# A change to a kernel

A Trainium2 kernel in raw Bass. Each change is traced through the code before it is run; then its result is given, and at the end why.

## The inputs

From the reference program:

~~~python
D_MODEL = 1024
BATCH = 1
SEQ = 512
DEPTH = 2
DEC_BATCH = 8
DEC_SEQ = 8
PAST_LEN = 2048
PAGE_SIZE = 128
N_MIXERS = 2
N_ATTN_LAYERS = (DEPTH + N_MIXERS - 1) // N_MIXERS
N_REC_LAYERS = DEPTH // N_MIXERS
N_HEADS = 16
QK_NOPE = 64
QK_ROPE = 32
V_HEAD = 64
Q_LORA = 512
KV_LORA = 256
ROPE_THETA = 10000.0
SOFTMAX_SCALE = (QK_NOPE + QK_ROPE) ** -0.5
Q_BLOCK = 128
LRU_WIDTH = D_MODEL
N_LRU_BLOCKS = 8
LRU_BLOCK = LRU_WIDTH // N_LRU_BLOCKS
LRU_C = 8.0
REC_CONV_W = 4
D_FF = 3 * D_MODEL
FFN_CONV_W = 3
EPS = 1e-6
kernel_name = "hybrid_mla_rglru_convffn_step"
~~~

The reference program's inputs, by name, type and shape:

~~~text
x_prompt: float32 [1, 512, 1024]
x_sample: float32 [8, 8, 1024]
cache_ckv: float32 [1, 160, 128, 256]
cache_krope: float32 [1, 160, 128, 32]
page_table: int32 [8, 16]
state_lru_h: float32 [1, 8, 1024]
state_lru_conv: float32 [1, 8, 3, 1024]
state_ffn_conv: float32 [2, 8, 2, 3072]
norm_mix: float32 [2, 1024]
norm_ffn: float32 [2, 1024]
attn_w_down: float32 [1, 1024, 800]
attn_g_q_lora: float32 [1, 512]
attn_w_uq: float32 [1, 512, 1536]
attn_g_kv_lora: float32 [1, 256]
attn_g_qn: float32 [1, 64]
attn_g_qr: float32 [1, 32]
attn_g_kn: float32 [1, 64]
attn_g_kr: float32 [1, 32]
attn_w_uk: float32 [1, 256, 16, 64]
attn_w_uv: float32 [1, 256, 16, 64]
attn_w_o: float32 [1, 1024, 1024]
rec_w_in: float32 [1, 1024, 2048]
rec_conv_w: float32 [1, 4, 1024]
rec_conv_b: float32 [1, 1024]
rec_w_a: float32 [1, 8, 128, 128]
rec_b_a: float32 [1, 8, 128]
rec_w_i: float32 [1, 8, 128, 128]
rec_b_i: float32 [1, 8, 128]
rec_lambda: float32 [1, 1024]
rec_w_out: float32 [1, 1024, 1024]
ffn_w_up: float32 [2, 1024, 6144]
ffn_conv_w: float32 [2, 3, 3072]
ffn_conv_b: float32 [2, 3072]
ffn_w_down: float32 [2, 3072, 1024]
~~~

## The kernel

This version passes the check below. Parts that the changes do not touch are left out, as marked.

~~~python
from contextlib import ExitStack
import concourse.bass as bass
from concourse import mybir
F32 = mybir.dt.float32
F32R = mybir.dt.float32r
I32 = mybir.dt.int32
BF16 = mybir.dt.bfloat16
ALU = mybir.AluOpType
ACT = mybir.ActivationFunctionType
AX = mybir.AxisListType
P = 128
D = 1024
DC = D // P
TP, NB, TS = 512, 8, 8
TN = NB * TS
T = TP + TN
HT = T // 2
NH, DN, DR, DV = 16, 64, 32, 64
QL, KL = 512, 256
HQ = NH * TS
PAGES, PAGE = 16, 128
SEQ_BLOCKS = PAGES + 1
# ... lines 23 to 35 left out
DOWN0, UQ0, UK0, UV0, WO0 = 0, 7, 12, 15, 17
UQ_TILE = [UQ0 + p // 2 if p < 10 else UK0 + 2 for p in range(12)]
UQ_CHUNK = [0, 8, 1, 2, 9, 3, 10, 4, 5, 11, 6, 7]
UQ_ACC = [7, 8, 9, 10, 11, 13, 15, 16, 17, 18, 20, 22]
OUT_ACC, UK_ACC = {4: 12, 5: 14}, {9: 19, 10: 21}
AOFF = 23 - WO0
FFN0 = WO0 + 8
# ... lines 43 to 47 left out
RING, LEAD = 4, 2
R0, R1, XN, AP_ = 0, 9216, 17280, 26496
ARENA = 35136
A_UK, A_CKV, A_OT, A_V, A_QC, A_P = 0, 5120, 8576, 13184, XN, AP_
# ... lines 52 to 56 left out
def build(nc, I, O):
    with ExitStack() as ctx:
        def sb(name, shape, dt=F32):
            return ctx.enter_context(nc.sbuf_tensor(name, shape, dt))
        def sem(name):
            return ctx.enter_context(nc.semaphore(name))
        xT = sb("xT", [P, DC, T])
        raw_at = nc.sbuf_base
        raw = sb("raw", [P, RING, 1024])
        wlo = nc.alloc_sbuf_tensor_at("wlo", [P, RING, 1024], F32R, offset=raw_at)
        whi = sb("whi", [P, RING, 1024], F32R)
        cst_at = nc.sbuf_base
        cst = sb("cst", [P, C_ALL])
        arena_at = nc.sbuf_base
        arena = sb("arena", [P, ARENA])
        rpar = sb("rpar", [P, DC, R_ALL])
# ... lines 73 to 79 stand in the diff
        mask16 = sb("mask16", [P, 2, P], BF16)
        ps = ctx.enter_context(nc.psum_tensor("ps", [P, 8, 512], F32))
        def area(off, *dims, dt=F32):
            n = 1
            for d in dims:
                n *= d
            if dt is F32:
                v = arena[:, off:off + n]
            else:
                v = nc.alloc_sbuf_tensor_at(f"split_{off}_{n}", [P, n], dt, offset=arena_at + 4 * off)[:]
            if len(dims) == 2:
                return v.rearrange("p (a b) -> p a b", a=dims[0])
            if len(dims) == 3:
                return v.rearrange("p (a b c) -> p a b c", a=dims[0], b=dims[1])
            if len(dims) == 4:
                return v.rearrange("p (a b c d) -> p a b c d", a=dims[0], b=dims[1], c=dims[2])
            return v
        def f32(v):
            return v.bitcast(F32)
# ... lines 99 to 108 left out
        nmask = cst[0:TN, C_NM:C_NM + TN]
# ... lines 110 to 122 left out
        def load_tile(sp, t, src, it=0):
            if t >= RING:
                sp.wait_ge(w_used, t - RING + 1 + 4 * it)
            if t == UK0 + 1 + RING:
                sp.wait_ge(w_lo, UK0 + 2)
            sp.dma_start(raw[:, t % RING, :].rearrange("p (k n) -> p k n", n=P), src).then_inc(w_loaded[t % 4], 16)
# ... lines 129 to 133 left out
        def split_hi_half(act, t, h):
# ... lines 135 to 138 left out
            ins = act.copy(whi[:, t % RING, c], raw[:, t % RING, c])
            if h:
                ins.then_inc(w_hi, 1)
        def split_lo_half(pool, t, h):
# ... lines 143 to 145 left out
            ins = pool.tensor_tensor(wlo[:, t % RING, c], raw[:, t % RING, c], f32(whi[:, t % RING, c]), ALU.subtract)
            ins.then_inc(w_lo if h else w_lh, 1)
        def split_lo(pool, t, it=0):
            pool.wait_ge(w_hi, t + 1 + 4 * it)
            pool.tensor_tensor(wlo[:, t % RING, :], raw[:, t % RING, :], f32(whi[:, t % RING, :]),
                               ALU.subtract).then_inc(w_lo, 1)
        def split_lo_twice(pool, t):
            pool.wait_ge(w_hi, t + 1)
            for c in (slice(0, 512), slice(512, 1024)):
                ins = pool.tensor_tensor(wlo[:, t % RING, c], raw[:, t % RING, c], f32(whi[:, t % RING, c]), ALU.subtract)
            ins.then_inc(w_lo, 1)
# ... lines 157 to 209 left out
        class Chain:
            def __init__(self, eng, s, base=0):
                self.eng, self.s, self.n = eng, s, base
            def __call__(self, ins):
                ins.then_inc(self.s, 1)
# ... lines 215 to 233 left out
        def norm_chunk_dve(dve, i, c):
            dve.wait_ge(n_hi, DC * i + c + 1)
            dve.scalar_tensor_tensor(out=xn_lo[:, c, :], in0=xT[:, c, :], scalar=gain(i, c),
                                     in1=f32(xn_hi[:, c, :]), op0=ALU.mult, op1=ALU.subtract).then_inc(n_lo, 1)
# ... lines 238 to 272 left out
        def load_x(sp, i):
            if i < 4:
                sp.dma_start(xin[:, i, :], I["x_prompt"][0, i * P:(i + 1) * P, :]).then_inc(s_x[i], 16)
            else:
                sp.dma_start(xin[0:TN, 4, :], I["x_sample"].rearrange("b t d -> (b t) d")).then_inc(s_x[4], 16)
# ... lines 278 to 320 left out
        def input_sums(pe):
            pe.wait_ge(xt_ev, 3)
            for i in range(XTOK):
                n = P if i < 4 else TN
# ... lines 325 to 328 left out
        def input_squares(act):
            for i in range(XTOK):
                n = P if i < 4 else TN
# ... lines 332 to 336 left out
        def input_root(act):
            act.wait_ge(n_ss, 1)
            act.activation(rs[0][:, 0:TP], ps[:, 6, :], ACT.Ln, bias=EPS, scale=1.0 / D)
            act.activation(rs[0][:, TP:T], ps[:, 7, 0:TN], ACT.Ln, bias=EPS, scale=1.0 / D).then_inc(n_ln, 1)
            act.wait_ge(n_ln, 1)
            act.activation(rs[0], rs[0], ACT.Exp, scale=-0.5).then_inc(n_rs, 1)
        def keep_inputs(dve):
            for i in range(XTOK):
                n = P if i < 4 else TN
# ... lines 346 to 350 left out
                src = ps[:, b:b + 2, :].rearrange("p a (c t) -> p (a c) t", t=P) if i < 4 else \
                    ps[:, b, :].rearrange("p (c t) -> p c t", t=TN)
# ... lines 353 to 357 left out
            dve.wait_ge(xt_ev, XTOK)
            for c in range(DC):
                norm_chunk_dve(dve, 0, c)
        def keep_gains(dve):
# ... lines 362 to 368 stand in the diff
        dq = area(A_P + 4608, 4, T)
        cq_hi = area(A_P, 4, T, dt=F32R)
        cq_lo = area(A_P + 2304, 4, T, dt=F32R)
        ckv = area(A_CKV, 2, T)
# ... lines 373 to 375 left out
        onat = area(A_OT + 2304, 5, KL + DR)
        d_sq, d_ss, d_ln, d_rs = sem("d_sq"), sem("d_ss"), sem("d_ln"), sem("d_rs")
# ... lines 378 to 382 left out
        def down_src(t):
            n0 = min(t * P, QL + KL + DR - P)
# ... lines 385 to 387 left out
        def down_sum(pe, c):
            src, bank, added = d_total[c]
            pe.wait_ge(d_ac, added)
            if c == 6:
                pe.wait_ge(d_sq, 7)
                pe.wait_ge(d_ln, 1)
            n = P if c < 6 else DR
            ones_product(pe, bank, ones[0:n, 0:n], src[0:n, :], n=n).then_inc(d_ss, 1)
        def down_add(pool, c):
            pool.wait_ge(d_sq, c + 1)
# ... lines 398 to 401 left out
        def first_tiles(pe):
            wh = [whi[:, t, :].rearrange("p (k n) -> p k n", n=P) for t in range(2)]
            wl = [wlo[:, t, :].rearrange("p (k n) -> p k n", n=P) for t in range(2)]
# ... lines 405 to 435 left out
        def key_rotate(pe):
            pe.wait_ge(kr_n, 1)
            pe.wait_ge(d_ln, 3)
# ... lines 439 to 454 left out
        def down_act(act):
            for t in range(7):
# ... lines 457 to 461 left out
                act.activation(d_square[t][0:n, :], down_dst(t), ACT.Square).then_inc(d_sq, 1)
                if t == 4:
                    act.wait_ge(d_ss, 1)
# ... lines 465 to 467 left out
            act.wait_ge(d_ss, 2)
            inverse_root(act, two(rs[2]), pair(2), KL, d_ln, d_rs, 2)
        def rope_root(act):
            act.wait_ge(d_ss, 3)
            inverse_root(act, two(krw[0:DR, 3, :]), pair(3)[0:DR], DR, d_ln, d_rs, 3)
        def down_scale(dve, c):
            k = G_Q + c if c < 4 else G_KV + c - 4
            dve.wait_ge(d_rs, 1 if c < 4 else 2)
            dve.wait_ge(d_sq, c + 1)
            dve.scalar_tensor_tensor(out=down_dst(c), in0=down_dst(c), scalar=smallg[:, k:k + 1],
                                     in1=rs[1 if c < 4 else 2], op0=ALU.mult, op1=ALU.mult).then_inc(d_f, 1)
        def down_low(dve, c):
            dve.wait_ge(d_hi, c + 1)
            hi, lo = (cq_hi[:, c, :], cq_lo[:, c, :]) if c < 4 else (ckv_hi[:, c - 4, :], ckv_lo[:, c - 4, :])
            dve.tensor_tensor(lo, down_dst(c), f32(hi), ALU.subtract).then_inc(d_lo, 1)
# ... lines 483 to 510 left out
        def rope_key(dve):
            dve.wait_ge(d_rs, 3)
# ... lines 513 to 522 left out
        def rows_kept(act, a, g):
            act.wait_ge(on_ps, g + 1)
            b = 2 * (a % 2)
            act.copy(onat[:, 2 * g:2 * g + 2, :], ps[:, b:b + 2, 0:KL + DR]).then_inc(acc_free[a % 2], 1)
        def down_store(sp):
            sp.wait_ge(acc_free[0], OUT_ACC[5] // 2 + 1)
            sp.dma_start(O["ckv_prompt"][0, 0].rearrange("(i p) c -> p i c", p=P), onat[:, 0:4, 0:KL]).then_inc(s_onat, 16)
# ... lines 530 to 532 left out
            sp.dma_start(O["ckv_sample"][0].rearrange("b t c -> (b t) c"), onat[0:TN, 4, 0:KL]).then_inc(s_onat, 16)
# ... lines 534 to 569 left out
        def uk_low(pool, k):
# ... lines 571 to 573 left out
            pool.tensor_tensor(uk[:, 1, k, 896:1152], raw[:, t % RING, 768:1024], f32(uk[:, 0, k, 896:1152]),
                               ALU.subtract).then_inc(w_lo, 1)
# ... lines 576 to 590 left out
        def uq_sum(pe, p):
            pe.wait_ge(u_sq, p + 1)
            if p == 0:
                pe.wait_ge(s_cst, 16)
                pe.wait_ge(d_ln, 2)
# ... lines 596 to 633 left out
        def uq_act(act):
            for p in range(12):
# ... lines 636 to 639 left out
                if p == 0:
                    act.wait_ge(d_ss, 3)
# ... lines 642 to 671 left out
        def uq_finish(dve, p):
# ... lines 673 to 675 left out
            if c < 8:
                for k in range(2):
                    r = slice(DN * k, DN * k + DN)
                    ins = dve.scalar_tensor_tensor(out=qc[0:DN, 2 * c + k, :], in0=qraw[r, p % 2, :],
                                                   scalar=smallg[r, G_QNS:G_QNS + 1], in1=rs[p % 2][r, :],
                                                   op0=ALU.mult, op1=ALU.mult)
                ins.then_inc(u_f, 1)
# ... lines 683 to 697 left out
        def uq_place(eng, q):
            r = ROPES.index(q)
            eng.wait_ge(u_ch, 3 * r + 2)
            for k in range(4):
                part = slice(DR * k, DR * k + DR)
                ins = eng.tensor_tensor(qc[DN:DN + DR, 4 * (UQ_CHUNK[q] - 8) + k, :], qt[0][part, :], qt[1][part, :], ALU.add)
            ins.then_inc(u_ch, 1)
# ... lines 705 to 734 left out
        def value_block(pe, i):
# ... lines 736 to 748 left out
            for k in range(2):
                hi, lo = whi[:, (UV0 + k) % RING, col], wlo[:, (UV0 + k) % RING, col]
# ... lines 751 to 768 left out
        def values_pe(pe):
# ... lines 770 to 782 left out
            pe.transpose(ps[0:n, 0, KL:KL + DR], krw_rope[:, TP:T], ident[0:DR, 0:DR]).then_inc(on_ps, 1)
# ... lines 784 to 791 left out
        def values_dve(dve):
            key_evacuate(dve, 0)
            uq_done(dve, 11)
            for odd in range(2):
                pick = lambda v: v.rearrange("p (h o) t -> p h o t", o=2)[:, :, odd, :]
                ins = dve.tensor_scalar(pick(qs[DN * odd:DN * odd + DN, :, :]), pick(qc[0:DN, :, TP:T]),
                                        smallg[0:DN, G_KN:G_KN + 1], None, ALU.mult)
            ins.then_inc(qs_ok, 1)
            value_kept(dve, dve.tensor_copy, 2, v_dve)
            value_kept(dve, dve.tensor_copy, 3, v_dve)
            for k in range(4):
                ins = dve.tensor_copy(kcat[DN:DN + DR, k, :], krw_rope[:, :])
            ins.then_inc(k_rope, 1)
# ... lines 805 to 808 left out
            dve.tensor_copy(onat[0:TN, 4, :], ps[0:TN, 0, 0:KL + DR]).then_inc(on_ev, 1)
# ... lines 810 to 814 left out
            for j in range(4):
                dve.wait_ge(qa_hi, j + 1)
                dve.tensor_tensor(head_turn(qabs[1], j), ps[:, QA_BANK[j], :].rearrange("p (h b t) -> p b h t", h=8, b=NB),
                                  f32(head_turn(qabs[0], j)), ALU.subtract).then_inc(qa_lo, 1)
# ... lines 819 to 838 left out
        p_s, p_max, p_exp, p_inv, p_ok, p_t, p_tev, p_o, p_oev, p_n, p_nev = (
            sem("p_s"), sem("p_max"), sem("p_exp"), sem("p_inv"), sem("p_ok"), sem("p_t"), sem("p_tev"),
            sem("p_o"), sem("p_oev"), sem("p_n"), sem("p_nev"))
# ... lines 842 to 867 left out
        def key_norm(dve, j):
# ... lines 869 to 871 left out
            for k in range(2):
                r = slice(DN * k, DN * k + DN)
                ins = dve.scalar_tensor_tensor(out=kcat[0:DN, (2 * j + k) % 4, :], in0=kflat[j][r, :],
                                               scalar=smallg[r, G_KN:G_KN + 1], in1=rs[0][r, :],
                                               op0=ALU.mult, op1=ALU.mult)
            ins.then_inc(k_cat, 1)
# ... lines 878 to 900 left out
        def attend(pe, heads):
# ... lines 902 to 904 left out
            for kb in range(4):
                for h in heads:
# ... lines 907 to 909 left out
                    if kb == 3:
                        mm.then_inc(p_o, 1)
        LAG = 3
        def prompt_pe(pe):
# ... lines 914 to 937 left out
            attend(pe, [NH - 1])
        def prompt_act(act):
            for u in range(UNITS + LAG):
# ... lines 941 to 950 left out
                if u >= LAG:
# ... lines 952 to 954 left out
                    if qb == 0 and h >= 4:
                        act.wait_ge(p_o, h - 3)
# ... lines 957 to 960 left out
        def prompt_dve(dve):
            for u in range(UNITS + 1):
# ... lines 963 to 978 left out
                if u < UNITS:
                    if u % 8 == 1 and h // 2 < 7:
                        key_evacuate(dve, h // 2 + 1)
                    if (u == 5 or u % 8 == 4 and u > 4) and h // 2 < 7:
                        key_norm(dve, h // 2 + 1)
                    if u % 8 == 7 and u >= 15:
                        outputs(dve, u // 8 - 1)
# ... lines 986 to 992 stand in the diff
        def outputs(dve, j):
            dve.wait_ge(p_o, 2 * j + 2)
            if j == 0:
                dve.wait_ge(s_onat, 64)
            dve.tensor_copy(oT[:, j, 0:TP], ps[:, 6, :]).then_inc(p_oev, 1)
        def new_block(dve, g):
            dve.wait_ge(p_n, 8 * g + 8)
            for b in range(NB):
                ins = dve.tensor_tensor(snew[0:TN, b, g * 64:(g + 1) * 64].rearrange("p (h t) -> p h t", h=8),
                                        ps[0:TN, 7, :].rearrange("p (h b t) -> p b h t", h=8, b=NB)[:, b],
                                        nmask[:, b * TS:(b + 1) * TS].unsqueeze(1).to_broadcast([TN, 8, TS]), ALU.add)
            ins.then_inc(p_nev, 1)
        cpg = area(A_QC, 2 * PAGES, 260)
        s_all = [area(A_P + i * SEQ_BLOCKS * HQ, SEQ_BLOCKS, HQ) for i in range(2)]
        a_sb = [area(A_P + 2 * SEQ_BLOCKS * HQ + i * 512, 4, HQ) for i in range(2)]
        sqk = area(A_P + 2 * SEQ_BLOCKS * HQ + 1024, 2, 1024)
        ctxT = area(A_CKV, 2, NH, TN)
        ct_hi = area(A_CKV + 2048, 5, P, dt=F32R)
        ct_lo = area(A_CKV + 2048 + 5 * P, 5, P, dt=F32R)
        krp = sb("krp", [P, 8, DR])
        krT = sb("krT", [3 * DR, 2, P], F32R)
        qr_s = sb("qr_s", [3 * DR, 2, HQ], F32R)
        ssq = sb("ssq", [P, 2, 4 * NH])
        cx = area(A_V, KL)
        mx = area(A_V + 256, P)
        dg = area(A_V + 384, P)
        run = area(A_V + 512, 2 * P)
        mb = area(A_V + 768, P)
        x_run = sem("x_run")
# ... lines 1022 to 1027 stand in the diff
            sem("t_ps"), sem("t_hi"), sem("t_lo"), sem("kb_mm"), sem("kb_sq"), sem("a_ev"), sem("b_mm"),
            sem("sq_ok"))
        g_ln, g_rs, g_s1, g_s = sem("g_ln"), sem("g_rs"), sem("g_s1"), sem("g_s")
        q_hi, q_lo = sem("q_hi"), sem("q_lo")
        x_max, x_mt, x_col, x_dg, x_mb, x_sub, x_exp, x_ctx, x_cx, x_ct, x_cev = (
            sem("x_max"), sem("x_mt"), sem("x_col"), sem("x_dg"), sem("x_mb"), sem("x_sub"), sem("x_exp"),
            sem("x_ctx"), sem("x_cx"), sem("x_ct"), sem("x_cev"))
        s_init = sem("s_init")
        def first(b):
            return isinstance(b, int) and b == 0
        def page_load(sp, b, par, i, free):
            page = sp.value_load(pt[0:1, bass.ds(b * PAGES + i, 1)], min_val=0, max_val=I["cache_ckv"].shape[1] - 1)
            src = I["cache_ckv"][0][bass.ds(page, 1), :, :].rearrange("a p c -> p (a c)")
            if free and i in (0, 2):
                sp.wait_ge(t_ps, b * PAGES + i // 2 - 3)
            elif (free and i >= 4) or i >= 8 or (par and not free):
                sp.wait_ge(t_ps, b * PAGES + i - 6)
            sp.dma_start(cpg[:, par * PAGES + i, 0:KL], src).then_inc(pg_in[i % 8], 16)
            src = I["cache_krope"][0][bass.ds(page, 1), :, :].rearrange("a p c -> p (a c)")
            sp.dma_start(krp[:, i % 8, :], src).then_inc(pg_in[i % 8], 16)
        def turn(pe, b, par, i):
# ... lines 1049 to 1053 left out
            for k in range(2):
                mm = pe.transpose(ps[:, bank, k * P:(k + 1) * P], cpg[:, par * PAGES + i, k * P:(k + 1) * P], ident)
# ... lines 1056 to 1066 left out
        def page_products(pe, b, par, i):
# ... lines 1068 to 1090 left out
            pe.wait_ge(kr_in, b * PAGES + i + 1)
            pe.matmul(ps[:, 5 + g % 2, (i % 4) * HQ:(i % 4 + 1) * HQ], krT[:, i % 2, :], qr_s[:, par, :],
                      start=True, stop=True).then_inc(b_mm, 1)
        def tail_pe(pe, b, par, i):
            if i == 3:
                pe.wait_ge(x_max, b + 1)
                pe.wait_ge(x_cev, b + 1)
                pe.transpose(ps[:, 7, 0:P], mx, ident).then_inc(x_mt, 1)
            if i == 5:
                pe.wait_ge(x_dg, b + 1)
                pe.matmul(ps[:, 7, P:2 * P], ones, dg, start=True, stop=True).then_inc(x_mb, 1)
# ... lines 1102 to 1111 stand in the diff
                    mm.then_inc(x_ctx, 1)
            if i == 15:
                pe.wait_ge(x_cx, b + 1)
                for k in range(2):
                    mm = pe.transpose(ps[:, 7, k * P:(k + 1) * P], cx[:, k * P:(k + 1) * P], ident)
                mm.then_inc(x_ct, 1)
        def seq_pe(pe, b, par, tail, last):
            for i in range(PAGES):
# ... lines 1120 to 1124 left out
                if tail:
                    tail_pe(pe, b - 1, 1 - par, i)
        def hi_act(act, b, par, i):
# ... lines 1128 to 1130 left out
            n = 3 * P if i % 4 == 0 else KL
            if i % 4 == 0 and (i or not first(b)):
                act.wait_ge(kr_in, b * PAGES + i)
# ... lines 1134 to 1149 left out
        def query_low(dve, b, par, first):
            if not first:
                dve.wait_ge(kb_mm, 3 * PAGES * (b - 1))
                dve.wait_ge(b_mm, PAGES * (b - 1))
                dve.wait_ge(x_ctx, b - 1)
# ... lines 1155 to 1157 left out
            dve.tensor_tensor(qr_s[DR:2 * DR, par, :], snew[DN:DN + DR, bass.ds(b, 1), :].rearrange("p a q -> p (a q)"),
                              f32(qr_s[2 * DR:3 * DR, par, :]), ALU.subtract).then_inc(q_lo, 1)
        def query_new(dve, b, par):
            dve.tensor_copy(s_all[par][0:TN, PAGES, :], snew[0:TN, bass.ds(b, 1), :].rearrange("p a q -> p (a q)"))\
               .then_inc(q_nw, 1)
        def seq_act(act, b, par, tail, last):
            for i in range(PAGES):
                if tail and i == 6:
# ... lines 1166 to 1182 left out
                if i % 4 == 0 and (i >= 8 or not first(b)):
                    act.wait_ge(g_s1, b * 4 + g - 1)
                act.copy(a_sb[g % 2][:, i % 4, :], ps[:, 2, q0:q0 + HQ]).then_inc(a_ev, 1)
                if i % 4 == 0 and (i or not first(b)):
# ... lines 1187 to 1192 stand in the diff
                        act.wait_ge(q_lo, NB)
                    split_hi_half(act, WO0 + n // 2, n % 2)
        def max_kept(act, b):
            act.wait_ge(x_mb, b + 1)
# ... lines 1197 to 1199 left out
        def part_exp(act, b, par, c):
            act.wait_ge(x_sub, 4 * b + c + 1)
            v = part(s_all[par], c).rearrange("p a b -> p (a b)")
            act.activation(v, v, ACT.Exp).then_inc(x_exp, 1)
        def lo_dve(dve, b, par, i):
# ... lines 1205 to 1207 left out
            n = 3 * P if i % 4 == 0 else KL
            if i % 4 == 0 and (i or not first(b)):
                dve.wait_ge(kr_in, b * PAGES + i)
            dve.tensor_tensor(ct_all(ct_lo, i), ps[:, 4 - i % 2, 0:n], f32(ct_all(ct_hi, i)), ALU.subtract).then_inc(t_lo, 1)
        def rope_pool(pool, b, i):
# ... lines 1213 to 1216 left out
            if n:
                pool.wait_ge(kr_in, n)
# ... lines 1219 to 1222 left out
            pool.tensor_copy(krT[2 * DR:3 * DR, i % 2, :], rope_rows(ct_lo, i)).then_inc(kr_in, 1)
        def group_pool(pool, b, g):
            n = b * 4 + g
            pool.wait_ge(kr_in, min(4 * n + 7, PAGES * NB))
            pool.wait_ge(g_rs, n + 1)
            pool.wait_ge(a_ev, 4 * n + 4)
            if b >= 2:
                pool.wait_ge(x_ctx, b - 1)
            dst = s_all[b % 2][:, 4 * g:4 * g + 4, :].rearrange("p a (h t) -> p (a h) t", t=TS)
            pool.tensor_tensor(dst, a_sb[g % 2].rearrange("p a (h t) -> p (a h) t", t=TS),
                               ssq[:, g % 2, :].unsqueeze(2).to_broadcast([P, 4 * NH, TS]), ALU.mult).then_inc(g_s1, 1)
        LO_PAGES = [3, 4, 6, 7, 14, 15]
        def sample_pool(pool):
            rope_pool(pool, 0, 0)
            for n in range(PAGES * NB):
# ... lines 1238 to 1240 left out
                    group_pool(pool, (n // 4 - 1) // 4, (n // 4 - 1) % 4)
                if n == PAGES:
                    pool.wait_ge(p_oev, DC)
                if n // PAGES == 1:
# ... lines 1245 to 1250 stand in the diff
                    split_lo_half(pool, WO0 + m // 2, m % 2)
                    pool.wait_ge(w_lo, WO0 + m // 2 + 1) if m % 2 else pool.wait_ge(w_lh, m // 2 + 4)
            group_pool(pool, LAST, 3)
        def group_dve(dve, b, par, g):
# ... lines 1255 to 1257 left out
            flat = s_all[par][:, 4 * g:4 * g + 4, :].rearrange("p a q -> p (a q)")
            dve.tensor_tensor(flat, flat, ps[:, 5 + g % 2, :], ALU.add).then_inc(g_s, 1)
            dve.wait_ge(g_s, n + 1)
            if g == 0:
                if not (isinstance(b, int) and b == 0):
                    dve.wait_ge(x_max, b)
# ... lines 1264 to 1267 left out
                    dve.tensor_tensor(run, run, flat[:, 2 * k * P:2 * (k + 1) * P], ALU.max).then_inc(x_run, 1)
        def tail_dve(dve, b, par, i):
            if i == 2:
                dve.wait_ge(x_run, 8 * b + 7)
                dve.tensor_tensor(mx, run[:, 0:P], run[:, P:2 * P], ALU.max).then_inc(x_run, 1)
                dve.wait_ge(x_run, 8 * b + 8)
                dve.wait_ge(q_nw, b + 1)
                dve.tensor_tensor(mx, mx, s_all[par][:, PAGES, :], ALU.max).then_inc(x_max, 1)
            if i == 4:
                dve.wait_ge(x_mt, b + 1)
                dve.tensor_reduce(cols[:, 12:13], ps[:, 7, 0:P], AX.X, ALU.max).then_inc(x_col, 1)
                dve.wait_ge(x_col, 2 * b + 1)
                dve.tensor_scalar(dg, ident, cols[:, 12:13], None, ALU.mult).then_inc(x_dg, 1)
            if 6 <= i <= 9:
                if i == 6:
                    dve.wait_ge(x_mbs, b + 1)
                v = part(s_all[par], i - 6)
                dve.tensor_tensor(v, v, mb.unsqueeze(1).to_broadcast([P, len(PARTS[i - 6]), HQ]),
                                  ALU.subtract).then_inc(x_sub, 1)
            if i == 14:
                dve.wait_ge(x_ctx, b + 1)
                dve.reciprocal(cols[:, 13:14], ps[:, 7, KL:KL + 1]).then_inc(x_col, 1)
                dve.wait_ge(x_col, 2 * b + 2)
                dve.tensor_scalar(cx, ps[:, 7, 0:KL], cols[:, 13:14], None, ALU.mult).then_inc(x_cx, 1)
            if i == 15:
                dve.wait_ge(x_ct, b + 1)
                for k in range(2):
                    ins = dve.tensor_copy(ctxT[:, k, :, bass.ds(b * TS, TS)],
                                          ps[:, 7, k * P:(k + 1) * P].rearrange("p (h t) -> p h t", t=TS))
                ins.then_inc(x_cev, 1)
        def seq_dve(dve, b, par, tail, last):
            for i in range(PAGES):
# ... lines 1300 to 1305 left out
                dve.tensor_reduce(ssq[:, (i // 4) % 2, (i % 4) * NH:(i % 4 + 1) * NH],
                                  sqk[:, i % 2, :].rearrange("p (h e) -> p h e", e=DN), AX.X, ALU.add)\
                   .then_inc(sq_ok, 1)
                if i % 4 == 1 and (i > 1 or not first(b)):
                    if i == 1:
                        group_dve(dve, b - 1, 1 - par, 3)
                    else:
# ... lines 1313 to 1318 stand in the diff
        LAST = NB - 1
        WO_PAGES = [1, 2, 3, 5, 11, 13, 14, 15]
        def sample_pe(pe):
            seq_pe(pe, 0, 0, False, False)
            pe.wait_ge(p_nev, 2)
            pe.wait_ge(s_init, 2)
# ... lines 1325 to 1327 left out
            seq_pe(pe, LAST, 1, True, True)
            wo_first(pe, 0, range(DC))
            wo_first(pe, 1, range(5))
            tail_pe(pe, LAST, 1, 3)
            wo_first(pe, 1, range(5, DC))
            tail_pe(pe, LAST, 1, 5)
            wo_first(pe, 2, range(5))
            for i in range(10, 14):
                tail_pe(pe, LAST, 1, i)
            wo_first(pe, 2, range(5, DC))
            tail_pe(pe, LAST, 1, 15)
# ... lines 1339 to 1341 left out
            for h in range(NH):
                r = slice(DV * (h % 2), DV * (h % 2) + DV)
                for k in range(2):
                    mm = pe.matmul(ps[r, 6, (h // 2) * TN:(h // 2 + 1) * TN], uv2[:, k, h * DV:(h + 1) * DV],
# ... lines 1346 to 1348 left out
        o1_hi = area(A_V + 1024, DC, HT, dt=F32R)
# ... lines 1350 to 1353 left out
        def wo_tile(d):
            t = (WO0 + d) % RING
            return whi[:, t, :].rearrange("p (k n) -> p k n", n=P), wlo[:, t, :].rearrange("p (k n) -> p k n", n=P)
        def wo_bank(d):
            p = 2 * ((WO0 + d + AOFF) % 2)
            return (p if d in (0, 1) or d >= 4 else d + 2), p + 1
        def wo_first(pe, d, ks):
            if ks[0] == 0:
                pe.wait_ge(w_lo, WO0 + d + 1)
# ... lines 1363 to 1372 left out
        def wo_second(pe, d):
            if d >= 2:
                pe.wait_ge(acc_free[(WO0 + d) % 2], (WO0 + d + AOFF) // 2)
# ... lines 1376 to 1382 left out
        def wo_both(pe, d):
            pe.wait_ge(w_lo, WO0 + d + 1)
            pe.wait_ge(acc_free[(WO0 + d) % 2], (WO0 + d + AOFF) // 2)
# ... lines 1386 to 1393 left out
        def prompt_low(pool, c):
            pool.wait_ge(o_pl, 2 * c + 1)
            pool.tensor_tensor(o1_lo[:, c, 0:HT], oT[:, c, 0:HT], f32(o1_hi[:, c, :]), ALU.subtract).then_inc(o_pl, 1)
        def wo_add(dve, d):
            t = WO0 + d
# ... lines 1399 to 1409 left out
        def sample_act(act):
# ... lines 1411 to 1417 left out
            seq_act(act, LAST, 1, True, True)
            group_act(act, LAST, 3)
            max_kept(act, LAST)
            for c in range(4):
                part_exp(act, LAST, 1, c)
            act.wait_ge(o_ev, 1)
            for c in range(DC):
                act.copy(o2_hi[:, c, :], oT[:, c, HT:T]).then_inc(d_hi, 1)
        def sample_dve(dve):
# ... lines 1427 to 1433 stand in the diff
                seq_dve(dve, r * 2 + 1, 1, True, False)
                seq_dve(dve, r * 2 + 2, 0, True, False)
            seq_dve(dve, LAST, 1, True, True)
            group_dve(dve, LAST, 1, 3)
            for i in range(PAGES):
                tail_dve(dve, LAST, 1, i)
            dve.wait_ge(o_mm, 1)
            dve.tensor_copy(oT[:, :, TP:T], ps[:, 6, :].rearrange("p (c t) -> p c t", c=DC)).then_inc(o_ev, 1)
            for c in range(DC):
                dve.wait_ge(d_hi, c + 7)
                dve.tensor_tensor(o2_lo[:, c, :], oT[:, c, HT:T], f32(o2_hi[:, c, :]), ALU.subtract).then_inc(d_lo, 1)
        def sample_sp(sp):
            sp.wait_ge(s_small, 16 * SMALL_DMAS)
            sp.wait_ge(p_n, 8)
            for b in range(2):
                if b:
                    sp.wait_ge(s_init, 2)
# ... lines 1451 to 1463 stand in the diff
            w = I[name][0].rearrange("(k p) n -> p k n", p=P)
            return lambda d: w[:, :, d * P:(d + 1) * P]
        def proj_act(act, t0, i, split):
            for d in range(DC):
# ... lines 1468 to 1487 left out
        def rec_out_pe(pe):
# ... lines 1489 to 1492 left out
            low_last_product(pe, OUT0, OUT0 + AOFF, h_hi, h_lo, part=first, ready=chunk_ready)
            low_last_product(pe, OUT0 + 1, OUT0 + 1 + AOFF, h_hi, h_lo, part=first)
            pe.wait_ge(r_ta, DC)
            low_last_product(pe, OUT0 + 2, OUT0 + 2 + AOFF, h_hi, h_lo, part=first, out=third, low=())
            low_last_product(pe, OUT0, OUT0 + AOFF, h_hi, h_lo, part=last, ready=chunk_ready).then_inc(w_used, 1)
            low_last_product(pe, OUT0 + 1, OUT0 + 1 + AOFF, h_hi, h_lo, part=last).then_inc(w_used, 1)
            low_last_product(pe, OUT0 + 2, OUT0 + 2 + AOFF, h_hi, h_lo, part=last, out=third, low=range(DC)).then_inc(w_used, 1)
# ... lines 1500 to 1511 left out
        fpar = sb("fpar", [P, FC, F_ALL])
        SG = FW - 1 + TS
        S = {k: sem(f"f_{k}") for k in ("nat", "par", "parev", "conv", "silu", "h", "ch", "tail", "tailev", "store")}
# ... lines 1515 to 1557 left out
        def pair_sum(dve, l, t0, s, p, i):
# ... lines 1559 to 1566 left out
            elif i == 1:
                dve.tensor_tensor(a21, a11, a21, ALU.subtract).then_inc(f_sum, 1)
            elif i == 2:
                dve.wait_ge(f_sum, SUM0 + 4 * n + 1)
                dve.tensor_tensor(s_raw[b][:, 1, :], s_raw[b][:, 0, :], a11, ALU.subtract).then_inc(f_sum, 1)
            else:
                dve.wait_ge(f_sum, SUM0 + 4 * n + 3)
                dve.tensor_tensor(s_raw[b][:, 2, :], a12, s_raw[b][:, 1, :], ALU.subtract).then_inc(f_sum, 1)
# ... lines 1575 to 1597 left out
        def pair_low(pool, l, t0, s, p):
# ... lines 1599 to 1604 left out
            def sum_low(i):
                pool.tensor_tensor(s_lo_op[b][:, i, :], s_raw[b][:, i, :], f32(s_hi(b, i)), ALU.subtract).then_inc(f_lo, 1)
            def half_low(half, u, s_):
                pool.tensor_tensor(half(wlo, u), half(raw, u), f32(half(whi, u)), ALU.subtract).then_inc(s_, 1)
# ... lines 1609 to 1627 left out
        def pair_product(pe, bank, wh, wl, op, ks, first, last, resumed=True, low=None):
# ... lines 1629 to 1731 left out
        def add(dve, p, i, j, bank, sem_=None):
            v = xT[:, 2 * p + i, j * HT:(j + 1) * HT]
            ins = dve.tensor_tensor(v, v, ps[:, bank, 0:HT], ALU.add)
            if sem_:
                ins.then_inc(sem_, 1)
# ... lines 1737 to 1863 left out
        def ffn_act(act, l, t0, i, nxt):
            def up(s, r, first=False, last=False):
                R = (l * THIRDS + s) * 4 + r
                hi = t_hi_op[:, bass.ds(r, 1), :, :].rearrange("p a o n -> p (a o) n")
                for j in range(2):
# ... lines 1869 to 1897 left out
                    if j == 0:
                        act.copy(hi[:, B11, :], hf[:, 0, 0:HT]).then_inc(f_cast, 1)
                        act.wait_ge(f_raw, RAW0 + 6 * R + 2)
                        act.copy(hi[:, T1, :], t_raw_at(r, T1, 1)).then_inc(f_cast, 1)
                    else:
                        act.copy(hi[:, B21:B22 + 1, :], hf[:, 1, :].rearrange("p (a n) -> p a n", a=2)).then_inc(f_cast, 1)
                        act.wait_ge(f_raw, RAW0 + 6 * R + 6)
                        act.copy(hi[:, T3:T4 + 1, :], t_raw_at(r, T3, 3)).then_inc(f_cast, 1)
# ... lines 1906 to 1947 left out
        def ffn_dve(dve, l, t0, nxt):
# ... lines 1949 to 1992 left out
            def first_operands(R, r):
                hi, rw, lo = t_hi_op[:, r, :, :], t_raw[r], t_lo_op[r]
                dve.tensor_tensor(rw[:, T1, :], hf[:, 0, HT:T], hf[:, 0, 0:HT], ALU.subtract).then_inc(f_raw, 1)
# ... lines 1996 to 1998 left out
                dve.tensor_tensor(lo[:, T1, :], rw[:, T1, :], f32(hi[:, T1, :]), ALU.subtract).then_inc(S["h"], 1)
            def second_operands(s, R, r):
                hi, rw, lo = t_hi_op[:, r, :, :], t_raw[r], t_lo_op[r]
                dve.tensor_tensor(rw[:, T3, :], hf[:, 1, HT:T], hf[:, 0, HT:T], ALU.subtract).then_inc(f_raw, 1)
# ... lines 2003 to 2005 left out
                dve.tensor_tensor(rw[:, T4, :], hf[:, 1, 0:HT], rw[:, T2, :], ALU.subtract).then_inc(f_raw, 1)
# ... lines 2007 to 2009 left out
                dve.tensor_tensor(lo[:, B21:B22 + 1, :], hf[:, 1, :].rearrange("p (a n) -> p a n", a=2),
                                  f32(hi[:, B21:B22 + 1, :]), ALU.subtract).then_inc(S["h"], 1)
                dve.wait_ge(f_cast, 4 * R + 4)
                dve.tensor_tensor(lo[:, T3:T4 + 1, :], rw[:, T3:T4 + 1, :], f32(hi[:, T3:T4 + 1, :]),
                                  ALU.subtract).then_inc(S["h"], 1)
# ... lines 2015 to 2032 left out
        def tails_pe(pe, second):
# ... lines 2034 to 2037 left out
            for c in range(16, FC) if second else range(16):
                mm = pe.transpose(ps[0:2 * FT, 4 + c % 16 // 4, c % 4 * P:(c % 4 + 1) * P], ftail[:, c, :], ident)
                if c % 4 == 3:
                    mm.then_inc(S["tail"], 1)
        def tails_act(act, second):
            for c in range(4, FC // 4) if second else range(4):
                act.wait_ge(S["tail"], c + 1)
# ... lines 2045 to 2057 left out
        XC = XB - XP
# ... lines 2059 to 2227 left out
        def rec_conv(dve, n, ch):
# ... lines 2229 to 2238 left out
            for k in range(1, RW):
                ins = dve.scalar_tensor_tensor(out=out, in0=buf[:, k:k + XC],
# ... lines 2241 to 2244 left out
            ins.then_inc(r_conv, 1)
# ... lines 2246 to 2279 left out
        def rec_low(eng, n):
            eng.wait_ge(r_yh, n + 1)
            eng.tensor_tensor(h_lo[:, n, :], yh[:, n % 2, :], f32(h_hi[:, n, :]), ALU.subtract).then_inc(r_yl, 1)
# ... lines 2283 to 2311 left out
        def rec_pool(pool):
            for n in range(DC + 1):
# ... lines 2314 to 2319 left out
                if n < DC:
                    pool.wait_ge(r_hi, n + 1)
                    src, hi, lo = prompt_new(xcv[:, n % 2, :], 0), f32(xch[:, n % 2, :]), xcl[:, n % 2, :]
                    pool.tensor_tensor(lo[:, 0:TP], src[0], hi[:, 0:TP], ALU.subtract)
                    pool.tensor_tensor(rec_new(lo), src[1], rec_new(hi), ALU.subtract).then_inc(r_lo, 1)
# ... lines 2325 to 2380 left out
        def out_keep(act, d):
# ... lines 2382 to 2385 left out
            if d == 5:
                act.wait_ge(xt_ps, XTOK + 5)
                act.copy(yn[0:TN, 4, 0:512], ps[0:TN, 4, :]).then_inc(xt_ev, 1)
            if d == 6:
# ... lines 2390 to 2394 left out
                act.copy(yn[0:TN, 4, 512:768], ps[0:TN, 7, 0:256]).then_inc(xt_ev, 1)
            if d == 7:
# ... lines 2397 to 2400 left out
                act.copy(yn[0:TN, 4, 768:1024], ps[0:TN, 0, 0:256]).then_inc(xt_ev, 1)
# ... lines 2402 to 2408 left out
        def out_store(sp):
# ... lines 2410 to 2413 left out
            sp.dma_start(sample[:, 0:512], yn[0:TN, 4, 0:512]).then_inc(s_x[0], 16)
# ... lines 2415 to 2417 left out
            sp.dma_start(sample[:, 512:768], yn[0:TN, 4, 512:768]).then_inc(s_x[0], 16)
# ... lines 2419 to 2422 left out
        def _(sp):
# ... lines 2424 to 2443 left out
            wo = proj_src("attn_w_o")
            for d in range(4, DC):
                load_tile(sp, WO0 + d, wo(d))
            sp.wait_ge(x_ctx, NB)
# ... lines 2448 to 2462 left out
        def _(pool):
# ... lines 2464 to 2475 left out
            pool.wait_ge(w_lo, WO0)
# ... lines 2477 to 2593 left out
~~~

## The check

Each version is built for the chip and then run in the instruction-level simulator with its race detector on. The run must end, and the outputs must be finite and agree with the reference within bounds. A version can fail by a data race, a semaphore race, a deadlock, NaN or inf, wrong values, a read of memory that it has not written, or a refusal by the build. The simulator fills memory that was never written with NaN and refuses most reads of bytes that still belong to an earlier tile.

## Change 1, to the kernel above

~~~diff
--- before.py
+++ after.py
@@ -73,7 +73,7 @@
         smallg = sb("smallg", [P, 12])
         work = sb("work", [P, 5 * T])
         snew = sb("snew", [P, NB, HQ])
-        cnat = sb("cnat", [TN, KL + 1])
+        cnat = sb("cnat", [TN, KL + 2])
         krw_rope = sb("krw_rope", [DR, T])
         pt = sb("pt", [1, NB * PAGES], I32)
         cols = sb("cols", [P, 32])
@@ -362,7 +362,7 @@
             dve.wait_ge(s_cst, 16)
             dve.tensor_copy(mask16[:, 0, :], ident)
             dve.tensor_copy(mask16[:, 1, :], cmask).then_inc(s_gs, 1)
-            dve.memset(cnat[:, KL:KL + 1], 1.0)
+            dve.memset(cnat[:, KL:KL + 2], 1.0)
             dve.wait_ge(s_small, 16 * SMALL_DMAS)
             dve.tensor_scalar(smallg[:, G_QNS:G_QRS + 1], smallg[:, G_QN:G_QR + 1], SCALE, None,
                               ALU.mult).then_inc(s_gs, 1)
@@ -986,7 +986,7 @@
                     if u in (32, UNITS - 1):
                         new_block(dve, 0 if u == 32 else 1)
                     if u == 32:
-                        dve.memset(cpg[:, 0:PAGES, KL:KL + 1], 1.0).then_inc(s_init, 1)
+                        dve.memset(cpg[:, 0:PAGES, KL:KL + 2], 1.0).then_inc(s_init, 1)
             lo_dve(dve, 0, 0, 0)
             query_low(dve, 0, 0, True)
             outputs(dve, 7)
@@ -1022,6 +1022,58 @@
         PARTS = [range(0, 5), range(5, 9), range(9, 13), range(13, SEQ_BLOCKS)]
         def part(v, c):
             return v[:, PARTS[c][0]:PARTS[c][-1] + 1, :]
+        HALVED = NB - 2
+        c_rows = wlo[:].rearrange("p a b -> p (a b)")
+        c_last = area(A_P + 7424, 260, dt=F32R)
+        c_new = sb("c_new", [TN, 264], F32R)
+        c_new_lo = area(A_P + 7424 + 776, KL, dt=F32R)
+        cpg_lo = area(A_QC, 2 * PAGES, 260, dt=F32R)
+        s_lo = [area(A_P + i * SEQ_BLOCKS * HQ, SEQ_BLOCKS, HQ, dt=F32R) for i in range(2)]
+        s_hi_of = [area(A_V + 3328, 5, HQ, dt=F32R), area(A_P + 7424 + 264, 4, HQ, dt=F32R)]
+        row_hi, ROW_HI0 = d_ss, 4
+        row_lo, ROW_LO0 = d_rs, 4
+        prob_hi, PROB_HI0 = d_ln, 3
+        prob_lo, PROB_LO0 = d_sq, 7
+        def row_high(k):
+            if k == PAGES:
+                return c_new[:, 0:KL + 2]
+            return c_last[:, 0:KL + 2] if k == PAGES - 1 else c_rows[:, 260 * k:260 * k + KL + 2]
+        def row_low(par, k):
+            return c_new_lo[0:TN, :] if k == PAGES else cpg_lo[:, par * PAGES + k, 0:KL]
+        def rows_high_act(act, b, par, i):
+            if i == 0 and b:
+                act.wait_ge(x_ctx, b)
+            if i == 0 and b == 0:
+                act.copy(row_high(PAGES), cnat[:, :]).then_inc(row_hi, 1)
+            for k in (2 * i, 2 * i + 1):
+                act.copy(row_high(k), cpg[:, par * PAGES + k, 0:KL + 2]).then_inc(row_hi, 1)
+        def rows_low_pool(pool, b, par, i):
+            if i == 0 and b == 0:
+                pool.wait_ge(row_hi, ROW_HI0)
+                pool.tensor_tensor(row_low(par, PAGES), cnat[:, 0:KL], f32(row_high(PAGES))[:, 0:KL], ALU.subtract)\
+                    .then_inc(row_lo, 1)
+            for k in (2 * i, 2 * i + 1):
+                pool.wait_ge(row_hi, ROW_HI0 + PAGES * b + k + 1)
+                pool.tensor_tensor(row_low(par, k), cpg[:, par * PAGES + k, 0:KL], f32(row_high(k))[:, 0:KL],
+                                   ALU.subtract).then_inc(row_lo, 1)
+            pool.wait_ge(row_lo, ROW_LO0 + PAGES * b + 2 * i + 2)
+        def probs_high_act(act, b, par, c):
+            act.wait_ge(x_exp, 4 * b + c + 1)
+            act.copy(s_hi_of[c % 2][:, 0:len(PARTS[c]), :], part(s_all[par], c)).then_inc(prob_hi, 1)
+        def probs_low_dve(dve, b, par, c):
+            dve.wait_ge(prob_hi, PROB_HI0 + 4 * b + c + 1)
+            dve.tensor_tensor(part(s_lo[par], c), part(s_all[par], c), f32(s_hi_of[c % 2][:, 0:len(PARTS[c]), :]),
+                              ALU.subtract).then_inc(prob_lo, 1)
+        def context_halved(pe, b, par, c):
+            pe.wait_ge(prob_lo, PROB_LO0 + 4 * b + c + 1)
+            pe.wait_ge(row_lo, ROW_LO0 + PAGES * b + min(PARTS[c][-1] + 1, PAGES))
+            for j, k in enumerate(PARTS[c]):
+                n = P if k < PAGES else TN
+                hi, lo = s_hi_of[c % 2][0:n, j, :], s_lo[par][0:n, k, :]
+                pe.matmul(ps[:, 7, 0:KL + 2], hi, row_high(k), start=(k == 0), stop=False)
+                pe.matmul(ps[:, 7, 0:KL], hi, row_low(par, k), start=False, stop=False)
+                mm = pe.matmul(ps[:, 7, 0:KL + 2], lo, row_high(k), start=False, stop=(k == SEQ_BLOCKS - 1))
+            return mm
         pg_in = [sem(f"pg_in{i}") for i in range(8)]
         kr_in, x_mbs, q_nw = sem("kr_in"), sem("x_mbs"), sem("q_nw")
         t_ps, t_hi, t_lo, kb_mm, kb_sq, a_ev, b_mm, sq_ok = (
@@ -1102,10 +1154,13 @@
             if 10 <= i <= 13:
                 if i == 10:
                     pe.wait_ge(x_mbs, b + 1)
-                pe.wait_ge(x_exp, 4 * b + i - 9)
-                for k in PARTS[i - 10]:
+                if b < HALVED:
+                    mm = context_halved(pe, b, par, i - 10)
+                else:
+                    pe.wait_ge(x_exp, 4 * b + i - 9)
+                for k in PARTS[i - 10] if b >= HALVED else ():
                     n = P if k < PAGES else TN
-                    rhs = cpg[:, par * PAGES + k, 0:KL + 1] if k < PAGES else cnat[:, :]
+                    rhs = cpg[:, par * PAGES + k, 0:KL + 1] if k < PAGES else cnat[:, 0:KL + 1]
                     mm = pe.matmul(ps[:, 7, 0:KL + 1], s_all[par][0:n, k, :], rhs, start=(k == 0),
                                    stop=(k == SEQ_BLOCKS - 1))
                 if i == 13:
@@ -1187,6 +1242,11 @@
                     group_act(act, b if i else b - 1, i // 4 - 1 if i else 3)
                 if tail and 7 <= i <= 10:
                     part_exp(act, b - 1, 1 - par, i - 7)
+                if tail and b - 1 < HALVED:
+                    if i < PAGES // 2:
+                        rows_high_act(act, b - 1, 1 - par, i)
+                    if 9 <= i <= 12:
+                        probs_high_act(act, b - 1, 1 - par, i - 9)
                 if last and i in WO_PAGES:
                     n = WO_PAGES.index(i)
                     if n == 0:
@@ -1245,6 +1305,9 @@
                     pool.wait_ge(kr_in, n + 2)
                     (prompt_low if n % 2 else prompt_high)(pool, n % PAGES // 2)
                     pool.wait_ge(o_pl, n % PAGES + 1)
+                if 1 <= n // PAGES <= HALVED and n % PAGES < PAGES // 2:
+                    pool.wait_ge(kr_in, n + 2)
+                    rows_low_pool(pool, n // PAGES - 1, (n // PAGES - 1) % 2, n % PAGES)
                 if n // PAGES == LAST and n % PAGES in LO_PAGES:
                     m = LO_PAGES.index(n % PAGES)
                     pool.wait_ge(kr_in, min(n + 2, PAGES * NB))
@@ -1313,6 +1376,8 @@
                         group_dve(dve, b, par, i // 4 - 1)
                 if tail:
                     tail_dve(dve, b - 1, 1 - par, i)
+                    if b - 1 < HALVED and 9 <= i <= 12:
+                        probs_low_dve(dve, b - 1, 1 - par, i - 9)
                 if i == 14 and not last:
                     query_low(dve, b + 1, 1 - par, isinstance(b, int) and b == 0)
                     query_new(dve, b + 1, 1 - par)
@@ -1427,7 +1492,7 @@
             dve.wait_ge(p_tev, UNITS)
             dve.memset(s_all[0][TN:P, PAGES, :], NEG).then_inc(x_cev, 1)
             dve.memset(s_all[1][TN:P, PAGES, :], NEG)
-            dve.memset(cpg[:, PAGES:2 * PAGES, KL:KL + 1], 1.0).then_inc(s_init, 1)
+            dve.memset(cpg[:, PAGES:2 * PAGES, KL:KL + 2], 1.0).then_inc(s_init, 1)
             query_new(dve, 0, 0)
             seq_dve(dve, 0, 0, False, False)
             for r in range(3):
@@ -1451,13 +1516,17 @@
                 for i in range(PAGES):
                     page_load(sp, b, b % 2, i, False)
             wo = proj_src("attn_w_o")
-            sp.wait_ge(p_o, NH)
-            for d in range(4):
-                load_tile(sp, WO0 + d, wo(d))
-            with sp.Fori(0, 3) as r:
+            with sp.Fori(0, 2) as r:
                 for par in range(2):
                     for i in range(PAGES):
                         page_load(sp, r * 2 + 2 + par, par, i, True)
+            for b in (LAST - 1, LAST):
+                for i in range(PAGES):
+                    page_load(sp, b, b % 2, i, True)
+                    if b == LAST and i == 3:
+                        sp.wait_ge(x_ctx, HALVED)
+                        for d in range(4):
+                            load_tile(sp, WO0 + d, wo(d))
             sp.wait_ge(kb_mm, 3 * PAGES * NB)
             sp.dma_start(uv2, I["attn_w_uv"][0].rearrange("(k p) h d -> p k (h d)", p=P)).then_inc(s_uv, 16)
         def proj_src(name):
~~~

### Trace

1. The diff, hunk by hunk.
- `cnat` grows to KL+2 = 258 columns; both `cnat` ones and `cpg` ones (two memsets) become two columns wide.
- New views: `c_rows` (the bytes of `wlo`, hence of `raw`), `c_last`, `c_new_lo`, `s_hi_of[1]` (arena tail), `s_hi_of[0]` (A_V+3328), `cpg_lo` and `s_lo` (in place on `cpg`, `s_all`); new tensor `c_new`. Reused semaphores: d_ss, d_rs, d_ln, d_sq.
- PE: sequences 0–5 use three F32R products per block into bank 7.
- ACT, Pool, DVE: calls for the splits.
- SP: `wait_ge(p_o, NH)` goes, the loop shrinks to two trips, sequences 6 and 7 are static, and W_o tiles load after `x_ctx` 6.

2. Arena extents. A_P = 26496. `s_all` takes 2×17×128 = 4352 words, `a_sb` 1024 and `sqk` 2048, ending at A_P+7424. `c_last` runs 7424–7684, `s_hi_of[1]` 7688–8200, `c_new_lo` 8200–8456; the arena has 8640 past A_P. `s_hi_of[0]` needs 5×128 = 640 words: 16512–17152, below XN = 17280. It starts where `o1_hi` ends: A_V+1024+8×288 = A_V+3328. `c_rows` with k = 14 ends at 260×14+258 = 3898 of 4096. No printed overlap.

3. Space. `c_new` adds 264×4 = 1056 bytes and `cnat` 4. C_ALL, R_ALL and F_ALL are left out, so no total can be formed.

4. Operand legality. All six operands of `context_halved` are F32R; widths are 258, 256 and 258, within one 512-column bank. Blocks have n = 128 or 64 partitions starting at 0. PARTS lengths 5, 4, 4, 4 fit `s_hi_of` (5 for even c, 4 for odd). Pool touches SBUF only. Names `split_{off}_{n}`: `s_lo[0]` gives 26496_2176 while `cq_hi` gives 26496_2304, which are distinct.

5. Semaphore bases. d_ss is waited at 1, 2, 3 by its consumers, so its old total is 3; the `c_new` copy makes 4 = ROW_HI0. d_rs and d_ln are raised through `inverse_root` with indices 1 to 3, so 3 each; `c_new_lo` makes d_rs 4 = ROW_LO0, and PROB_HI0 = 3. `for t in range(7)` raises d_sq to 7 = PROB_LO0. Old waits belong to the projection phase, before these increments.
First trip: Pool raises `row_lo` to 4, 5, 6 and waits 4+0+0+2 = 6. Last, b=5, i=7: it waits 4+80+16 = 100, and 4+96 = 100 is reached. PE's c=3 asks min(17,16) = 16 rows, matching.

6. Could ACT or Pool alter `cpg` while it is still being transposed? `rows_high_act(b)` runs in `seq_act(b+1)`, after ACT's split of sequence b's transposes. Pool writes in place only after `row_hi`, which follows that. The next load of the slot waits on `t_ps`: page 0 of b+2 needs 16(b+2)−3, thirteen pages of sequence b+1 turned. PE waited for `row_lo` before those products, and the Trainium skill's TensorE page states that matmuls start and complete in program order. The exact place of `turn` is left out, but the reload thresholds are unchanged and the products sit at the same tail steps.

7. Does `c_rows` get overwritten while PE reads it? At i=0, b≥1, `act.wait_ge(x_ctx, b)` covers sequence b−1's last product. For W_o, `sp.wait_ge(x_ctx, HALVED)` = 6 means sequence 5 has finished; sequences 6 and 7 do not use `c_rows`. Pool's reads precede PE's through `row_lo`.

8. `s_hi_of[0]` is rewritten for c=2 at ACT's i=11, with only an `x_exp` wait. Is PE's c=0 (tail i=10) finished? Just before, ACT copies `a_sb` page 11 from bank 2, a product of PE's iteration 11, which follows tail 10. In-order PE completion orders the reads; DVE's read of c=0 precedes via PE's `prob_lo` wait. The wait line for that copy is left out, but the copy cannot be correct without product 11. The same holds for c=3 at i=12 against c=1 at i=11.

9. `s_lo` in place: DVE waits `prob_hi`, and ACT's high copy follows `x_exp`. Reuse by `group_pool` waits `x_ctx, b - 1`; `query_new` at i=14 follows DVE's `x_ctx` wait in `tail_dve`. Rows 64–127 of block 16 once held NEG, and exp made them 0; the residual is finite and near 0, and `mx` only takes it as an extra lower bound. PE uses rows 0:64 there.

10. PSUM bank 7. Only k=0's first product has start=True and covers columns 0–257, so `row_low` and `lo` accumulate on set bits. `x_mt` (i=3) and `x_mb` (i=5) precede it; the transposes at i=15 wait `x_cx`. Column 256 sums hi·1 + lo·1, the full denominator; only lo·lo is dropped, which is tiny.

11. Deadlock. At n=16(b+1)+i Pool blocks on ACT's iteration i. ACT there needs product i, whose `kr_in` n+1 Pool has already supplied, since it waits `kr_in, n + 2` first. At i=4 ACT wants `g_s1` of group 4b−1 in the numbering of the running sequence, issued by Pool within n//4 = 4b; its g_rs comes from ACT's i=0. PE's c=0 at i=10 needs DVE's i=9 and ACT's i=9, and neither needs PE past iteration 9. In sequence 7 ACT's i=1 wants a W_o tile; SP needs only pages 0–3 (t_ps 109, 110) and `x_ctx` 6, raised in sequence 6. No cycle.

12. Removed `p_o` wait: it guarded the raw loads, now guarded by `x_ctx` 6, which is later on the same PE queue. `load_tile`'s own w_used waits remain. `whi` is not newly written.

13. Ones columns: ACT first reads column 257 of parity 0 in sequence 1, behind DVE's sequence-0 signals, which follow both memsets. Parity 1 is read later still. `cnat[:, KL:KL+2]` is set in `keep_gains`. DMA loads touch 0:KL only, so the ones survive.

14. Symbolic b: `b < HALVED` needs Python integers on PE and ACT. DVE's `for r in range(3)` is static; the PE and ACT loop headers are left out. SP makes no such comparison inside its Fori.

15. Weighing: no printed line yields a fault. The riskiest access is ACT's c=2 rewrite of `s_hi_of[0]`, closed by the preceding `act.copy(a_sb[g % 2][:, i % 4, :], ps[:, 2, q0:q0 + HQ])`, which depends on a later PE product. The residual risks are unseen space and loop headers. The forecast is a pass.

Verdict before the run: it passes the check (chance of passing: 75 in 100).

### Result

The version read memory that it had not written, or went out of bounds.

~~~text
RuntimeError: Attempt to read data for sbuf tensor arena (id: 11) accessed memory that's potentially conflicting with
  - split_26496_2176_65 (line 89, 
~~~

## Trying a fix

The message, cut after its line 89, says that a read through `arena` met bytes belonging to `split_26496_2176`. That is `s_lo[0]`: offset A_P = 26496, 17×128 = 2176 words. `probs_low_dve` writes its c=3 part over blocks 13–16 on all 128 partitions. Two sequences later `group_pool` rewrites blocks 0–15 through `arena`, but `query_new` rewrites block 16 only on rows 0:TN. Rows 64–127 still belong to the split view when `tail_dve` at i=2 reads `s_all[par][:, PAGES, :]` into `mx`. The setting line is the `part(s_lo[par], c)` write; parity 1 has the same slip. The low write of block 16 must stop at row TN, all that PE uses. One cure there serves both parities and leaves the NEG rows to `arena`, as before the change.

~~~diff
--- before.py
+++ after.py
@@ -1063,6 +1063,12 @@
         def probs_low_dve(dve, b, par, c):
             dve.wait_ge(prob_hi, PROB_HI0 + 4 * b + c + 1)
-            dve.tensor_tensor(part(s_lo[par], c), part(s_all[par], c), f32(s_hi_of[c % 2][:, 0:len(PARTS[c]), :]),
-                              ALU.subtract).then_inc(prob_lo, 1)
+            k0 = PARTS[c][0]
+            full = min(len(PARTS[c]), PAGES - k0)
+            ins = dve.tensor_tensor(s_lo[par][:, k0:k0 + full, :], s_all[par][:, k0:k0 + full, :],
+                                    f32(s_hi_of[c % 2][:, 0:full, :]), ALU.subtract)
+            if full < len(PARTS[c]):
+                ins = dve.tensor_tensor(s_lo[par][0:TN, PAGES, :], s_all[par][0:TN, PAGES, :],
+                                        f32(s_hi_of[c % 2][0:TN, full, :]), ALU.subtract)
+            ins.then_inc(prob_lo, 1)
         def context_halved(pe, b, par, c):
             pe.wait_ge(prob_lo, PROB_LO0 + 4 * b + c + 1)
~~~

Every byte of `s_all` read through `arena` is now either rewritten through it or never written through `s_lo`. Blocks 13–15 keep 128 rows, block 16 takes 64, and `prob_lo` still rises once per part, on the second DVE write for c=3, as other printed pairs do. `cpg_lo` stops at KL and its pages are reloaded whole. Later sequences and the W_o phase were not reached, so a hidden race or overlap there is the main risk. Chance of passing: 77 in 100.

The patched version passed the check.

The run confirms that the patched version passes and that confining block 16's low write to 64 rows clears the refusal; it was not run on a chip, and the message names no reader, so the i=2 read is inferred. The patch removes the refusal, keeps the split whole and costs one more DVE instruction per split sequence. PE never uses the padding rows of block 16 in its context products, and in `mx` their finite values only shift the softmax, so by the printed code the patch only quiets the check and mends no fault that a chip would meet. The rows that the try calls NEG hold NEG only until the first exponential over them. "must stop at row TN" is too strong: rewriting rows TN:P through `arena` before the reads would serve too.

## Why change 1 failed

The rule is in the check: the simulator "refuses most reads of bytes that still belong to an earlier tile". Before the change, from the NEG memset on, the printed lines wrote the padding rows only under the arena name.

The code indicates that only the checker objects: a chip has no view names, the bytes are finite, and an extra candidate near 0 only shifts the softmax (not run).

The trace in hindsight. Step 9 went wrong. It reached the exact rows and closed them by value: "the residual is finite and near 0, and `mx` only takes it as an extra lower bound". That arithmetic is tenable, but the check also refuses reads by ownership, and step 9 never asked under which name the bytes were last written.

The 0 that step 9 gives for those rows holds only for sequence 0 and, in the other buffer, sequence 1; no printed line writes NEG again, so in sequence 2 those rows would give the exponential of about minus the maximum before the split.

Step 2's "No printed overlap" speaks of the new regions it lists and leaves out the deliberate alias `s_lo`. Step 15's "no printed line yields a fault" was false for the same reason as step 9, and it ranked an `s_hi_of` rewrite as the riskiest access instead of this one. That rewrite stands unchanged in the patched version, which passed.

To carry over. When a change writes results in place through a second tensor name over live bytes, list for each partition range and block which name wrote last before every later read, and under which name that read is made, including padding rows that a partial rewrite skips. A harmless value does not close an ownership check.
